# A change to a kernel

A Trainium2 kernel in raw Bass. Each change is traced through the code before it is run; then its result is given, and at the end why.

## The inputs

From the reference program:

~~~python
D_MODEL = 1024
BATCH = 1
SEQ = 256
DEPTH = 2
CHUNK = 64
NORM_EPS = 1e-6
A_HEAD_DIM = 64
A_WIDTH = D_MODEL // 2
A_HEADS = A_WIDTH // A_HEAD_DIM
A_DECAY_LORA = 64
A_ICLR_LORA = 64
A_VRES_LORA = 32
A_GATE_LORA = 128
A_GN_EPS = 64e-5
B_HEAD_DIM = 128
B_WIDTH = D_MODEL // 2
B_HEADS = B_WIDTH // B_HEAD_DIM
B_CONV = 4
EVEN_IN = 3 * A_WIDTH + 4 * B_WIDTH + 2 * B_HEADS
MIX_WIDTH = A_WIDTH + B_WIDTH
C_HEAD_DIM = 64
C_HEADS = D_MODEL // C_HEAD_DIM
C_WIDTH = C_HEADS * C_HEAD_DIM
C_WINDOW_CHUNKS = 8
C_MAX_REL = 256
D_FF = 4 * D_MODEL
PLE_DIM = 256
N_EVEN = (DEPTH + 1) // 2
N_ODD = DEPTH // 2
GRID_W = 64
CTX_LEN = 256
HEAD_DIM = 64
Q_BLOCK = 128
ROPE_THETA = 10000.0
EPS = 1e-6
MIX_HALF = D_MODEL // 2
NA_HEADS = MIX_HALF // HEAD_DIM
NA_WIN_R = 8
NA_WIN_C = 16
DA_VDIM = 2 * HEAD_DIM
DA_HEADS = MIX_HALF // DA_VDIM
GQA_Q_HEADS = MIX_HALF // HEAD_DIM
GQA_KV_HEADS = GQA_Q_HEADS // 4
HY_WIDTH = MIX_HALF
HY_EMB_DIM = 33
HY_FILTER_ORDER = 64
def setup_inputs(seed=0):
    out = dict(first_inputs(seed))
    for name, value in second_inputs(seed + 1).items():
        if name != "x":
            out[name + "_2"] = value
    return out
def setup_inputs(seed=0):
    import zlib
    import numpy as np
    out = dict(_drawn_inputs(seed))
    spreads = {}
    factors = {'rwkv_w1': 5.432,
     'rwkv_w2': 5.354,
     'rwkv_k_k': 3.618,
     'rwkv_ln_g': 2.963,
     'rwkv_ln_b': 6.437,
     'gdn_norm_g': 2.847,
     'attn_q_g': 8.0,
     'attn_k_g': 8.0,
     'ffn_conv_b_2': 8.0,
     'na_q_gain_2': 8.0,
     'na_k_gain_2': 8.0,
     'na_rpb_2': 200.0,
     'da_q_gain_2': 8.0,
     'da_k_gain_2': 8.0,
     'da_lambda_q1_2': 8.0,
     'da_lambda_k1_2': 6.979,
     'da_lambda_q2_2': 8.0,
     'da_lambda_k2_2': 8.0,
     'da_subln_gain_2': 6.721,
     'gqa_q_gain_2': 8.0,
     'gqa_k_gain_2': 8.0,
     'hy_conv_b_2': 5.446,
     'hy_freq_2': 8.0}
    for name, (base, spread) in spreads.items():
        noise = np.random.default_rng([zlib.crc32(name.encode()), seed]).standard_normal(out[name].shape)
        drawn = base * np.exp(spread * noise) if base else spread * noise
        out[name] = jnp.asarray(drawn.astype(out[name].dtype))
    for name, factor in factors.items():
        out[name] = (out[name] * factor).astype(out[name].dtype)
    return out
~~~

## The kernel

This version passes the check below. Parts that the changes do not touch are left out, as marked.

~~~python
from contextlib import ExitStack
import math
import numpy as np
import concourse.bass as bass
from concourse import mybir
ACT = mybir.ActivationFunctionType
ALU = mybir.AluOpType
AX = mybir.AxisListType
F32 = mybir.dt.float32
P = 128
D = 1024
KT = D // P
# ... lines 13 to 57 left out
def neighbour_table(rpb):
    c = np.arange(64)
    start = np.clip(c - 8, 0, 48)[:, None]
    inside = (c[None, :] >= start) & (c[None, :] < start + 16)
    off = np.clip(c[None, :] - c[:, None] + 15, 0, 30)
    rows = np.arange(4)
    t = rpb[:, (rows[None, :] - rows[:, None] + 7)[:, None, :, None], off[None, :, None, :]]
    t = np.where(inside[None, None, :, None, :], t, NEG).reshape(8, 2, P, SEQ)
    return np.ascontiguousarray(t.transpose(2, 1, 0, 3).reshape(P, -1), np.float32)
def hyena_constants():
    n = SEQ
    t = np.linspace(0.0, 1.0, n, dtype=np.float32)[:, None]
    w = 2.0 * math.pi * np.arange(n, dtype=np.float32)[:, None] / n
    f = np.linspace(1e-4, 15, 16, dtype=np.float32)[None, :]
    z = np.concatenate([t, np.cos(f * w), -np.sin(f * w)], -1)
    zt = np.zeros((P, n))
    zt[:33] = z.T
    deltas = np.linspace(math.log(1e-2) / 1.5, math.log(1e-2) / 0.3, 512, dtype=np.float32)
    decay = np.exp(-t * np.abs(deltas))
    back = decay.copy()
    back[0] = 0.0
    dec = np.concatenate([decay.reshape(2, P, 512), back.reshape(2, P, 512)], 0).transpose(1, 0, 2).reshape(P, -1)
    tt = np.arange(n)[:, None].astype(np.float64)
    ff = np.arange(n + 1)[None, :].astype(np.float64)
    ang = 2 * np.pi * tt * ff / (2 * n)
    fre, fim = np.cos(ang), -np.sin(ang)
    fwd = np.zeros((P, 2, 2 * n + P))
    turn = fim[:, :P].copy()
    turn[:, 0] = fre[:, n]
    fwd[:, :, :n] = fre[:, :n].reshape(2, P, n).transpose(1, 0, 2)
    fwd[:, :, n:2 * n] = fim[:, :n].reshape(2, P, n).transpose(1, 0, 2)
    fwd[:, :, 2 * n:] = turn.reshape(2, P, P).transpose(1, 0, 2)
    cf = np.full((n, 1), 2.0)
    cf[0] = 1.0
    ire = cf * fre[:, :n].T / (2 * n)
    iim = cf * fim[:, :n].T / (2 * n)
    iim[0] = fre[:, n] / (2 * n)
    inv = np.concatenate([ire.reshape(2, P, n), iim.reshape(2, P, n)], 0).transpose(1, 0, 2)
    return (np.ascontiguousarray(np.concatenate([zt, dec], 1), np.float32),
# ... lines 97 to 105 stand in the diff
                + [(f"pproj{i}", 2048)] + [(f"pgate{i}.{h}", 4096) for h in range(2)])
    def ffn(i):
        return ([(f"cup{i}.{n}", 4096) for n in range(11)]
                + [(f"cdown{i}.{s}.{h}.{n}", 4096 if n < 2 else 3072) for s in range(2 - i) for n in range(3) for h in range(2)])
    plan += mlp(0) + [(f"qkv{i}", 4096) for i in range(6)] + [(f"aout{i}", 4096) for i in range(2)] + mlp(1)
    plan += [(f"win{i}", 4096) for i in (3, 4, 0, 1, 2, 5)] + [(f"wout{i}", 4096) for i in range(2)] + ffn(0)
    plan += [("hin1", 4096), ("hfilter", 3 * 64 + 1024), ("hin2", 4096), ("gq", 4096), ("gkv", 8 * 256), ("hin0", 4096)]
    plan += [(f"oout{i}", 4096) for i in range(2)] + ffn(1)
    return plan
COLS = {}
def column_plan():
    at, out = 0, {}
    for name, n in (("mix0", 8), ("mix1", 8), ("ffn0", 8), ("ffn1", 8), ("mu_proj", 12), ("mu_keep", 12), ("mu_lora", 24),
                    ("w0", 4), ("a0", 4), ("k_k", 4), ("k_a", 4), ("r_k", 4), ("conv", 48), ("attn_q", 1), ("attn_k", 1),
                    ("c", 16), ("fconv_w0", 66), ("fconv_b0", 22), ("fconv_w1", 66), ("fconv_b1", 22),
                    ("na_q", 1), ("na_k", 1), ("da_q", 1), ("da_k", 1), ("lam", 4), ("subln", 1), ("gqa_q", 1), ("gqa_k", 1),
                    ("hconv_w", 36), ("hconv_b", 12), ("hb", 3), ("hfreq", 1), ("hskip", 4), ("bada0", 48), ("bada1", 48)):
        out[name] = (at, n)
        at += n
    return out, at
ROWS = (("ln_g", 512), ("ln_b", 512), ("gdn_g", 128), ("a_log", 4), ("dt", 4), ("ple0", 1024), ("ple1", 1024))
def row_plan():
    at, out = 0, {}
    for name, n in ROWS:
        out[name] = (at, n)
        at += n
    return out, at
LOADS = ("x0", "x1", "ident", "colp", "const", "start", "mix_rows", "ctx", "ple0", "rel", "ple1", "even", "bias", "odd", "rows", "gates")
CPLAN, NCOL = column_plan()
RPLAN, NROW = row_plan()
CONST = shape_constants()
KPLAN = {}
_at = 0
for _k, _v in CONST.items():
    KPLAN[_k] = (_at, _v.shape[1])
    _at += _v.shape[1]
NCONST = _at
class Steps:
    def __init__(self, eng, done, marks, by=1):
# ... lines 145 to 149 left out
    def wait_ge(self, sem, n):
        key = str(sem)
        if n > self.seen.get(key, 0):
            self.eng.wait_ge(sem, n)
            self.seen[key] = n
    def mark(self, *names):
        for name in names:
            self.marks[name] = (self.done, self.n)
def build(nc, T, out, counts):
    with ExitStack() as ctx:
# ... lines 160 to 184 left out
        SCW = sb("SCW", [P, KT, 54])[:, :, :]
# ... lines 186 to 217 left out
        def at(name):
            if name not in marks:
                unknown.add(name)
                return 0
            return marks[name][1]
# ... lines 223 to 250 left out
        def pe_feature_block(wname, label, tok=SEQ, kt=KT, tiles=4, act_of=None, m0=0, col=None, after=None):
# ... lines 252 to 255 left out
            for m in range(tiles):
# ... lines 257 to 264 left out
                elif m % per == per - 1:
# ... lines 266 to 269 left out
        def pe_token_blocks(wnames, kts, label, lhs, tiles=2):
# ... lines 271 to 273 left out
            for wname, kt in zip(wnames, kts):
                w = weight(wname)[:, 0:kt * 512].rearrange("p (k c) -> p k c", k=kt)
                for t in range(tiles):
# ... lines 277 to 282 left out
                    elif k0 + kt == total:
# ... lines 284 to 365 left out
        def dve_left_sums(label, n, a, S, bufs=2):
# ... lines 367 to 433 left out
        def pe_seven_rows(label, names, groups, S, T, act_of, n, seq=None, between={}):
# ... lines 435 to 477 left out
        def dve_row_sums(label, q, names, cols, S, which, prev=None):
# ... lines 479 to 608 left out
        def pe_head_norm(label, sq, n, which="head_ones"):
# ... lines 610 to 875 left out
        def pe_ada(j, b=None):
            q = j % 12
            ps = open_bank(f"ada{j}", b)
            w = weight(f"ada{j // 12}.{q}").rearrange("p (k c) -> p k c", k=KT)
            for k in range(KT):
                r = 32 * (k % 4)
                last = mm(ps[r:r + 32, :], SCW[:, k, 22 - 2 * q:54 - 2 * q], w[:, k, :], k < 4, k >= 4)
            weight_used(last, f"ada{j // 12}.{q}")
            pe.mark(f"ada{j}")
        def dve_ada(j):
            ps = full(dve, f"ada{j}")
            if j % 12 == 0:
                if j:
                    dve.wait_ge(tensor_done, at(f"mod{j // 12 - 1}"))
                nc.vector.tensor_copy(ADR, ps[:, :]).then_inc(vector_done, dve.one())
            else:
                dve.wait_ge(vector_done, dve.n)
                tt(ADR, ADR, ps[:, :], ALU.add).then_inc(vector_done, dve.one())
            dve.mark(f"read ada{j}", f"ada row{j}")
        def pe_mod(i):
            pe.wait_ge(vector_done, at(f"ada row{12 * i + 11}"))
            ps = open_bank(f"mod{i}")
            for m in range(4):
                last = mm(ps[:, 32 * m:32 * m + 32], ADR[:, m * P:(m + 1) * P], K("ada_sum"), True, True)
            last.then_inc(tensor_done, pe.one())
            pe.mark(f"mod{i}")
        def dve_mod(i):
            ps = full(dve, f"mod{i}")
            src = ps[:, 0:P].rearrange("p (m c) -> p m c", m=4)[:, :, 0:24].rearrange("p m (j s) -> p j m s", s=2)
            bias = C(f"bada{i}", 0, 48).rearrange("p (j m) -> p j m", m=4).unsqueeze(3).broadcast_to([P, 12, 4, 2])
            tt(MOD[:, i].rearrange("p (j m) s -> p j m s", m=4), src, bias, ALU.add).then_inc(vector_done, dve.one())
            dve.wait_ge(vector_done, dve.n)
            dve.mark(f"read mod{i}")
            for m in (1, 4):
                c = MOD[:, i, 8 * m:8 * m + 8, :]
                ts(c, c, 1.0, None, ALU.add).then_inc(vector_done, dve.one())
            dve.wait_ge(vector_done, dve.n)
            dve.mark(f"mod{i} ready")
        def pe_lora_up():
            pe.wait_ge(scalar_done, at("lora hid"))
            w = weight("lora_out")[:, 0:1536].rearrange("p (k c) -> p k c", k=3)
# ... lines 917 to 929 left out
            pe.mark("slot of lora_out")
# ... lines 931 to 959 left out
        def pe_bgate(t):
            if t == 0:
                state["block"] = weight("bgate").rearrange("p (k c) -> p k c", k=KT)
# ... lines 963 to 965 left out
            if t:
                weight_used(last, "bgate")
# ... lines 968 to 970 left out
        def pe_bab():
            w = weight("bab")[:, 0:64].rearrange("p (k c) -> p k c", k=KT)
# ... lines 973 to 976 left out
            weight_used(last, "bab")
# ... lines 978 to 1058 left out
        def pe_bchunk_in(c):
            t, r = c // 2, slice(64 * (c % 2), 64 * (c % 2) + 64)
            pe.wait_ge(vector_done, at(f"bstate{c - 1}"))
            ps = open_bank(f"vn{c}")
            for h in range(4):
                last = mm(ps[r, h * P:(h + 1) * P], WT[:, t * 4 + h, r], SB_[:, h, :], True, True)
            last.then_inc(tensor_done, pe.one())
            pe.mark(f"vn{c}")
            state["ob"] = open_bank(f"ob{c}")
            for h in range(4):
                mm(state["ob"][r, h * P:(h + 1) * P], QD[:, t * 4 + h, r], SB_[:, h, :], h == 0, False)
        def pe_bchunk_out(c):
            t, r = c // 2, slice(64 * (c % 2), 64 * (c % 2) + 64)
            pe.wait_ge(vector_done, at(f"vn out{c}"))
            if c < 3:
                ps = open_bank(f"dsb{c}")
                for h in range(4):
                    last = mm(ps[:, h * P:(h + 1) * P], KD[r, t * 4 + h, :], VNb[r, h * P:(h + 1) * P], True, True)
                last.then_inc(tensor_done, pe.one())
                pe.mark(f"dsb{c}")
            ps = state["ob"] if c > 0 else open_bank(f"ob{c}")
            for h in range(4):
                last = mm(ps[r, h * P:(h + 1) * P], QK[r, t * 4 + h, :], VNb[r, h * P:(h + 1) * P], c == 0, True)
            last.then_inc(tensor_done, pe.one())
            pe.mark(f"ob{c}")
        def pe_mix():
            pe_feature_block("rkv1", "raw k")
            w = weight("lora_in")[:, 0:2048].rearrange("p (k c) -> p k c", k=KT)
            pe.wait_ge(vector_done, at("lora mixed1"))
            ps = open_bank("lora")
            for k in range(KT):
                for i in range(2):
                    r = slice(64 * i, 64 * i + 64)
                    last = mm(ps[r, 0:SEQ], w[:, k, r], MIXED[i][:, k, :], k == 0, k == KT - 1)
            last.then_inc(tensor_done, pe.one())
            pe.mark("lora wa")
            pe.wait_ge(vector_done, at("lora mixed2"))
            for k in range(KT):
                last = mm(ps[:, SEQ:512], w[:, k, P:SEQ], MIXED[2][:, k, :], k == 0, k == KT - 1)
# ... lines 1098 to 1103 stand in the diff
            def spread_keys():
                pe.wait_ge(vector_done, at("kk inv"))
                ps = [open_bank(f"kk wide{g}") for g in range(4)]
                for g in range(4):
                    r = slice(32 * g, 32 * g + 32)
# ... lines 1109 to 1116 stand in the diff
                for t in range(2):
                    pe_turn(f"{n}{t}", [src[:, g, t * P:(t + 1) * P] for g in range(4)])
# ... lines 1119 to 1126 stand in the diff
                pe.wait_ge(scalar_done, at("vt out"))
                for t in range(2):
                    ps = open_bank(f"lv{t}")
                    for hd in range(8):
                        for r in HALF:
                            last = mm(ps[r, hd * 64:hd * 64 + 64], LAK[r, slot8(t, hd), :], VT[r, t, hd * 64:hd * 64 + 64], True, True)
                    last.then_inc(tensor_done, pe.one())
                    pe.mark(f"lv{t}")
            def bonus():
                pe.wait_ge(vector_done, at("rkr"))
                ps = open_bank("bonus")
                for t in range(2):
                    for g in range(4):
                        last = mm(ps[:, t * 8 + 2 * g:t * 8 + 2 * g + 2], TMP[:, g, t * P:(t + 1) * P], K("head_pick32")[:, 0:2], True, True)
                last.then_inc(tensor_done, pe.one())
                pe.mark("bonus")
            for k in range(1, 6):
# ... lines 1144 to 1149 stand in the diff
                    elif k == 2:
                        own_values()
                    else:
                        bonus()
                        pe_bab()
                elif k == 4:
# ... lines 1156 to 1176 stand in the diff
                ps = open_bank(f"u{t}")
                for hd in range(8):
                    for r in HALF:
                        last = mm(ps[r, hd * 64:hd * 64 + 64], XT1[r, slot8(t, hd), :], LVT[r, t, hd * 64:hd * 64 + 64], True, True)
                last.then_inc(tensor_done, pe.one())
                pe.mark(f"u{t}")
            ps = [open_bank(f"apt{i}") for i in range(2)]
            for t in range(2):
                for g in range(4):
                    for h, i in ((0, 0), (1, 1), (1, 0), (0, 1)):
                        hd, to = 2 * g + h, slice((4 * t + g) * CH, (4 * t + g + 1) * CH)
                        last = mm(ps[i][HALF[h], to], AT_[HALF[i], t, hd * 64:hd * 64 + 64], XT1[HALF[i], slot8(t, hd), :], True, True)
            last.then_inc(tensor_done, pe.one())
# ... lines 1190 to 1212 stand in the diff
                for h in range(4):
                    for r in HALF:
                        last = mm(ps[r, h * P:(h + 1) * P], XT2[r, t * 4 + h, :], CVV[r, (4 * t + h) * P:(4 * t + h + 1) * P], True, True)
                last.then_inc(tensor_done, pe.one())
                pe.mark(f"ub{t}")
            ps = [open_bank(f"wb{i}") for i in range(2)]
            for n in range(8):
                for i, r in enumerate(HALF):
                    last = mm(ps[i][:, n * CH:(n + 1) * CH], KBP[r, n, :], XT2[r, n, :], True, True)
            last.then_inc(tensor_done, pe.one())
            pe.mark("wb0", "wb1")
# ... lines 1224 to 1233 stand in the diff
                m = 2 * h + j
                activation(dst[:, m, :], ps[:, j * SEQ:(j + 1) * SEQ], ACT.Identity, scale=C("mu_keep", 4 * i + m)).then_inc(scalar_done, act.one())
            act.mark(f"kept {n}.{h}")
        def act_bq(j):
            ps = full(act, f"bq.{j}")
            for i in range(2):
                m = 2 * j + i
                activation(cv(m), ps[:, i * SEQ:(i + 1) * SEQ], ACT.Identity, scale=C("conv", 36 + m)).then_inc(scalar_done, act.one())
            act.mark(f"bq kept{j}")
        def act_mix():
            for h in range(2):
                act_keep("k", 1, KF, h)
            ps = full(act, "lora")
            activation(LH[64:P, 0, :], ps[64:P, 0:SEQ], ACT.Copy).then_inc(scalar_done, act.one())
            activation(LH[0:64, 0, :], ps[0:64, 0:SEQ], ACT.Tanh).then_inc(scalar_done, act.one())
            activation(LH[:, 1, :], ps[:, SEQ:512], ACT.Sigmoid).then_inc(scalar_done, act.one())
            act.mark("read lora", "lora hid")
            act.wait_ge(vector_done, at("vn"))
            activation(SQK, VN1, ACT.Square).then_inc(scalar_done, act.one())
            act.mark("kk sq")
            act_keep("r", 0, R, 0)
            for h in range(2):
                ps = full(act, f"lora up0.{h}")
                for j in range(2):
                    m = 2 * h + j
                    activation(TMP[:, m, :], ps[:, j * SEQ:(j + 1) * SEQ], ACT.Sigmoid, bias=C("w0", m)).then_inc(scalar_done, act.one())
                act.mark(f"read lora up0.{h}")
            act.mark("lora sig0")
            for h in range(2):
                ps = full(act, f"lora up1.{h}")
                for j in range(2):
                    m = 2 * h + j
                    activation(AV[:, m, :], ps[:, j * SEQ:(j + 1) * SEQ], ACT.Sigmoid, bias=C("a0", m)).then_inc(scalar_done, act.one())
                act.mark(f"read lora up1.{h}")
            act.mark("lora sig1")
            for t in range(2):
                copy_out(act, f"gate a{t}", GA[:, t, :])
            ps = full(act, "kk ss")
            activation(INVK, ps[:, 0:SEQ], ACT.Sqrt, bias=K("eps")).then_inc(scalar_done, act.one())
# ... lines 1273 to 1291 left out
            for k in range(1, 6):
# ... lines 1293 to 1314 left out
                if k == 4:
# ... lines 1316 to 1321 left out
                    act.mark("v silu")
# ... lines 1323 to 1437 left out
            dve.wait_ge(vector_done, dve.n)
            tt(YA, YA, GA, ALU.mult).then_inc(vector_done, dve.one())
            dve.mark("ya src")
        def dve_bchunk_in(c):
            t, r = c // 2, slice(64 * (c % 2), 64 * (c % 2) + 64)
            if c == 0:
                nc.vector.tensor_copy(VNb[r, :], UB[r, t, :]).then_inc(vector_done, dve.one())
            else:
                ps = full(dve, f"vn{c}")
                tt(VNb[r, :], UB[r, t, :], ps[r, :], ALU.subtract).then_inc(vector_done, dve.one())
                dve.mark(f"read vn{c}")
            dve.mark(f"vn out{c}")
        def dve_bchunk_out(c):
            t, rb = c // 2, 64 * (c % 2)
            r = slice(rb, rb + 64)
            if c < 3:
                ps = full(dve, f"dsb{c}")
                dve.wait_ge(vector_done, dve.n)
                if c == 0:
                    nc.vector.tensor_copy(SB_, k4(ps[:, :])).then_inc(vector_done, dve.one())
                else:
                    for h in range(4):
                        stt(SB_[:, h, :], SB_[:, h, :], EG[:, 4 * t + h, rb + 63:rb + 64], ps[:, h * P:(h + 1) * P],
                            ALU.mult, ALU.add).then_inc(vector_done, dve.one())
                dve.mark(f"read dsb{c}", f"bstate{c}")
            copy_out(dve, f"ob{c}", YB[r, t, :], lambda ps: ps[r, :])
        def dve_mix():
            dve.wait_ge(vector_done, dve.n)
            tt(SHIFT[:, :, 1:SEQ], HT[:, :, 0:SEQ - 1], HT[:, :, 1:SEQ], ALU.subtract).then_inc(vector_done, dve.one())
            ts(SHIFT[:, :, 0:1], HT[:, :, 0:1], -1.0, None, ALU.mult).then_inc(vector_done, dve.one())
            dve.wait_ge(vector_done, dve.n)
            for i in range(3):
                for k in range(KT):
                    stt(MIXED[i][:, k, :], SHIFT[:, k, :], C("mu_lora", 8 * i + k), HT[:, k, 0:SEQ], ALU.mult, ALU.add).then_inc(vector_done, dve.one())
                dve.mark(f"lora mixed{i}")
            for h in range(2):
                dve_mixed("k", 1, KF, h)
            dve.wait_ge(vector_done, dve.n)
# ... lines 1476 to 1481 stand in the diff
            for g in range(4):
                nc.vector.tensor_tensor_scan(WI[:, g, :], K("carry"), TMP[:, g, :], 0.0, ALU.mult, ALU.add).then_inc(vector_done, dve.one())
            dve.wait_ge(vector_done, dve.n)
            tt(KK, WI, TMP, ALU.subtract).then_inc(vector_done, dve.one())
            dve.wait_ge(vector_done, dve.n)
            dve.mark("cw")
            dve.wait_ge(scalar_done, at("kk root"))
            nc.vector.reciprocal(INVK, INVK).then_inc(vector_done, dve.one())
            dve.mark("kk inv")
            dve.wait_ge(scalar_done, at("lora sig1"))
            for g in range(4):
                ts(TMP[:, g, :], AV[:, g, :], 1.0, C("k_a", g), ALU.subtract, ALU.mult).then_inc(vector_done, dve.one())
            dve.wait_ge(vector_done, dve.n)
            stt(KF, TMP, 1.0, KF, ALU.add, ALU.mult).then_inc(vector_done, dve.one())
            dve_mixed("r", 0, R, 1)
            for g in range(4):
                ps = full(dve, f"kk wide{g}")
                tt(VN1[:, g, :], VN1[:, g, :], ps[:, 0:SEQ], ALU.mult).then_inc(vector_done, dve.one())
                dve.mark(f"read kk wide{g}")
            dve.wait_ge(scalar_done, at("decays"))
            dve.wait_ge(vector_done, dve.n)
            stt(KK, KK, -1.0, VN1, ALU.mult, ALU.mult).then_inc(vector_done, dve.one())
            tt(AV, AV, VN1, ALU.mult).then_inc(vector_done, dve.one())
            dve.wait_ge(vector_done, dve.n)
            for g in range(4):
                stt(TMP[:, g, :], R[:, g, :], C("r_k", g), KF[:, g, :], ALU.mult, ALU.mult).then_inc(vector_done, dve.one())
            tt(AV, AV, WN, ALU.mult).then_inc(vector_done, dve.one())
            dve.wait_ge(vector_done, dve.n)
# ... lines 1510 to 1525 stand in the diff
                    dve_conv(2 * k - 2)
                if k < 5:
# ... lines 1528 to 1533 stand in the diff
                        dve.mark("lak ready")
                elif k == 4:
                    dve.wait_ge(scalar_done, at("ab out"))
                    dve.wait_ge(loaded["start"], at("rows 1c"))
                    tt(b3(ZZ), b3(ZZ), rows(DTr, 2), ALU.add).then_inc(vector_done, dve.one())
                    dve.wait_ge(vector_done, dve.n)
                    stt(ZN, ZZ, -1.0, ZZ, ALU.mult, ALU.min).then_inc(vector_done, dve.one())
                    dve.mark("z")
                else:
                    dve.wait_ge(scalar_done, at("softplus"))
                    stt(ZZ, ZZ, 0.0, ZN, ALU.max, ALU.add).then_inc(vector_done, dve.one())
                    dve.wait_ge(vector_done, dve.n)
                    stt(b3(GTt), b3(ZZ), -1.0, rows(ALr, 2), ALU.mult, ALU.mult).then_inc(vector_done, dve.one())
                    dve.wait_ge(vector_done, dve.n)
                    nc.vector.tensor_copy(GW, bc(GTt, [P, 8, P])).then_inc(vector_done, dve.one())
# ... lines 1549 to 1559 stand in the diff
                if k < 3:
                    dve_mask(*(("mrb", MRB, "own_upto"), ("mrk", MRK, "own_upto"))[k - 1])
                if k == 4:
                    dve.wait_ge(scalar_done, at("bqk root"))
# ... lines 1564 to 1572 stand in the diff
                    stt(cv(o + c), cv(o + c), gain, ps[:, a:a + SEQ], ALU.mult, ALU.mult).then_inc(vector_done, dve.one())
# ... lines 1574 to 1581 stand in the diff
            for i in range(2):
                copy_out(dve, f"apt{i}", APT.rearrange("p g (t i c) -> p i t g c", t=2, i=2)[:, i],
                         lambda ps: ps[:, :].rearrange("p (t g c) -> p t g c", t=2, g=4))
            dve.wait_ge(vector_done, dve.n)
            dve_chunk_in(0)
            copy_out(dve, "gc", GC, lambda ps: ps[:, 0:8])
            dve.wait_ge(vector_done, dve.n)
            for t in range(2):
                ps = k4(full(dve, f"gcb{t}")[:, :])
                for r in HALF:
                    tt(DT[r, 4 * t:4 * t + 4, :], ps[r, :, r], bc(GC[r, 4 * t:4 * t + 4], [CH, 4, CH]), ALU.subtract).then_inc(vector_done, dve.one())
            dve.wait_ge(vector_done, dve.n)
            ts(DT, DT, 0.0, None, ALU.min).then_inc(vector_done, dve.one())
            dve.mark("gcb in")
            dve.wait_ge(scalar_done, at("decay"))
            stt(LT2, own(full(dve, "kkb"), 8), -1.0, DT, ALU.mult, ALU.mult).then_inc(vector_done, dve.one())
            dve.mark("read kkb")
            dve.wait_ge(vector_done, dve.n)
            tt(LT2, LT2, BB, ALU.mult).then_inc(vector_done, dve.one())
            dve.wait_ge(vector_done, dve.n)
            dve_inverse_first("gdn", 0, LT2, XT2, XI2)
# ... lines 1603 to 1611 stand in the diff
            k8, v8 = KTQ.rearrange("p k (a c) -> p k a c", a=2), CVV.rearrange("p (a c) -> p a c", a=8)
            def wide(ap):
                return ap.rearrange("p (k a) -> p k a", a=2).unsqueeze(3).broadcast_to([P, 4, 2, P])
            def k42(ap):
                return ap.rearrange("p (k a) c -> p k a c", a=2)
            for k in range(1, 6):
                if k < 5:
                    dve_masked("gdn", k + 1, 0, MASKED2, LT2)
                if k < 4:
# ... lines 1621 to 1627 stand in the diff
                else:
# ... lines 1629 to 1637 stand in the diff
                elif k == 2:
                    dve.wait_ge(scalar_done, at("kv out"))
                    tt(v8, v8, bc(BETA, [P, 8, P]), ALU.mult).then_inc(vector_done, dve.one())
                    tt(k42(KBP), k8, wide(BEG), ALU.mult).then_inc(vector_done, dve.one())
                elif k == 3:
                    tt(k42(KD), k8, wide(KDS), ALU.mult).then_inc(vector_done, dve.one())
                    for t in range(2):
                        tt(QD[:, 4 * t:4 * t + 4, :], CVQK[:, 0:4, t * P:(t + 1) * P], EG[:, 4 * t:4 * t + 4, :], ALU.mult).then_inc(vector_done, dve.one())
                elif k == 4:
                    dve_y_centre()
                    dve_y_var()
            for t in range(2):
                copy_out(dve, f"ub{t}", UB[:, t, :])
            for i, r in enumerate(HALF):
                copy_out(dve, f"wb{i}", WT[:, :, r], lambda ps: own(ps, 8))
            dve.wait_ge(vector_done, dve.n)
            for c in range(4):
                dve_bchunk_in(c)
                if c == 1:
# ... lines 1657 to 1666 stand in the diff
            y = YB.rearrange("p t (h c) -> p (t h) c", h=4)
            tt(SQ8, y, y, ALU.mult).then_inc(vector_done, dve.one())
            dve.wait_ge(vector_done, dve.n)
            nc.vector.tensor_reduce(INV2, SQ8, AX.X, ALU.add).then_inc(vector_done, dve.one())
            dve.mark("ob sq")
            dve.wait_ge(scalar_done, at("ob root"))
            nc.vector.reciprocal(INV2, INV2).then_inc(vector_done, dve.one())
            dve.wait_ge(vector_done, dve.n)
            tt(y, y, bc(INV2, [P, 8, P]), ALU.mult).then_inc(vector_done, dve.one())
            dve.wait_ge(vector_done, dve.n)
            tt(y, y, rows(NG, 8), ALU.mult).then_inc(vector_done, dve.one())
            dve.wait_ge(vector_done, dve.n)
            tt(YB, YB, GB, ALU.mult).then_inc(vector_done, dve.one())
            dve.mark("yb src")
            dve_mod(1)
        def pe_norm_sum(label, tiles):
            pe.wait_ge(scalar_done, at(label + " sq"))
            ps = open_bank(f"{label} ss")
            for q, a, src in tiles:
                last = mm(ps[32 * q:32 * q + 32, a:a + src.shape[-1]], K("head_pick32"), src, True, True)
            last.then_inc(tensor_done, pe.one())
            pe.mark(f"{label} ss")
        def act_norm_root(label, inv):
            ps = full(act, f"{label} ss")
            activation(inv, ps[:, :], ACT.Sqrt, bias=K("eps"), scale=1.0 / 64).then_inc(scalar_done, act.one())
            act.mark(f"read {label} ss", f"{label} root")
        def dve_norm_inverse(label, inv):
            dve.wait_ge(scalar_done, at(f"{label} root"))
            nc.vector.reciprocal(inv, inv).then_inc(vector_done, dve.one())
            dve.mark(f"{label} inv")
        def pe_norm_spread(label, inv):
            pe.wait_ge(vector_done, at(f"{label} inv"))
            ps = [open_bank(f"{label} wide{c}") for c in range(4)]
            for c in range(4):
                r = slice(32 * c, 32 * c + 32)
                last = mm(ps[c][:, :], K("head_sel")[r, :], inv[r, :], True, True)
            last.then_inc(tensor_done, pe.one())
            pe.mark(*[f"{label} wide{c}" for c in range(4)])
        def dve_norm_apply(label, places):
# ... lines 1706 to 1723 left out
                dve.mark(f"read rot {label}{b // 2}")
            tt(Q, Q, rows(rc[:, 0, :], n), ALU.mult).then_inc(vector_done, dve.one())
            dve.wait_ge(vector_done, dve.n)
            tt(Q, Q, tmp[:, 0:n, :], ALU.add).then_inc(vector_done, dve.one())
            dve.mark(f"{label} rotated")
        def keep_and_square(label, dst, sq, view=None):
            ps = full(act, label)
            s = ps[:, :] if view is None else view(ps)
            activation(dst, s, ACT.Copy).then_inc(scalar_done, act.one())
            activation(sq, s, ACT.Square).then_inc(scalar_done, act.one())
            act.mark("read " + label)
        def dve_add(label, h, tiles, gate=None):
            for t in tiles:
                ps = full(dve, f"{label}{h}.{t}")
                dst = X[:, t, h * 512:(h + 1) * 512]
                if gate is None:
                    tt(dst, dst, ps[:, :], ALU.add).then_inc(vector_done, dve.one())
                else:
                    tt(junk512, ps[:, :], gate(t)[:, h * 512:(h + 1) * 512], ALU.mult).then_inc(vector_done, dve.one())
                    dve.wait_ge(vector_done, dve.n)
                    tt(dst, dst, junk512, ALU.add).then_inc(vector_done, dve.one())
                    dve.wait_ge(vector_done, dve.n)
                dve.mark(f"read {label}{h}.{t}")
        def pe_start():
            pe.wait_ge(vector_done, at("fill zero"))
            pe_fill(12, ADR[:, 0:P])
            pe.wait_ge(loaded["ident"], at("ident in"))
            for t in range(2):
                pe_turn_tile("mix0", t, XN1)
                if t == 0:
                    pe_fill(3, ADR[:, 0:P])
            pe.wait_ge(vector_done, at("mix0 ready 1"))
        def act_start():
            act.wait_ge(vector_done, at("ada zero"))
            activation(SM[:, 254:255], SCW[:, 0, 0:1], ACT.Sqrt).then_inc(scalar_done, act.one())
            for t in range(2):
                act.wait_ge(loaded[f"x{t}"], at(f"x{t} in"))
                act.wait_ge(loaded["ident"], at("ident in"))
                act_rms("mix0", t, four(JK0[:, t, :]))
            act.wait_ge(loaded["colp"], at("colp in"))
            activation(SCW[:, :, 22:24], C("c", 0, 16).rearrange("p (k s) -> p k s", s=2), ACT.Silu).then_inc(scalar_done, act.one())
            act.wait_ge(vector_done, at("kept ready"))
        def dve_start():
            nc.vector.memset(ADR[:, 0:P], 0.0).then_inc(vector_done, dve.one())
            dve.mark("fill zero")
            nc.vector.memset(SCW, 0.0).then_inc(vector_done, dve.one())
            dve.mark("ada zero", "mix0 x0", "mix0 x1")
            for t in range(2):
                dve_unit("mix0", t, four(XN1[:, t, :]))
            dve.wait_ge(loaded["colp"], at("colp in"))
            for t in range(2):
                dve_turned("mix0", t, lambda t: C("mix0", 0, 8))
            for n in ("attn_q", "na_q", "da_q", "gqa_q"):
                ts(C(n), C(n), 0.125, None, ALU.mult).then_inc(vector_done, dve.one())
            ts(C("mu_keep", 0, 12), C("mu_keep", 0, 12), -1.0, 1.0, ALU.mult, ALU.add).then_inc(vector_done, dve.one())
            dve.mark("kept ready")
            ts(C("subln"), C("subln"), 1.0 - (0.8 - 0.6), None, ALU.mult).then_inc(vector_done, dve.one())
        def act_eout():
            for h in range(2):
                if h == 1:
                    act.wait_ge(vector_done, at("ob sq"))
                    activation(INV2, INV2, ACT.Sqrt, bias=K("eps"), scale=1.0 / P).then_inc(scalar_done, act.one())
                    act.mark("ob root")
                for t in range(2):
                    n = f"ymix turned {t}.{h}"
                    ps = full(act, n)
                    activation(HT[:, 4 * h:4 * h + 4, t * P:(t + 1) * P], k4(ps[:, :]), ACT.Copy).then_inc(scalar_done, act.one())
                    act.mark("read " + n)
            act_gate_rows()
        def dve_eout():
            pass
        def pe_eout():
            ws, pss = [], {}
            for h, (Y, src) in enumerate(((YA, "ya src"), (YB, "yb src"))):
                pe.wait_ge(vector_done, at(src))
                for t in range(2):
                    pe_turn(f"ymix turned {t}.{h}", [Y[:, t, i * P:(i + 1) * P] for i in range(4)])
                if h == 0:
                    pe_mod(1)
                for t in range(2):
                    pe.wait_ge(scalar_done, at(f"read ymix turned {t}.{h}"))
                for t in range(2):
# ... lines 1806 to 2259 left out
        def act_ffn(i, S):
# ... lines 2261 to 2267 left out
            def silu(m, j):
# ... lines 2269 to 2277 left out
            for m in range(2):
                silu(m, m)
            todo, last = [], 1
            joined = None
            for p in range(5):
                l = f"cup{i} {p}"
                for q in range(len(cup_groups[i])):
# ... lines 2285 to 2287 left out
                    for x in todo[:len(todo) // 2]:
                        silu(*x)
                    act_seven_copy(l, q, 5, CM5)
                    for x in todo[len(todo) // 2:]:
                        silu(*x)
# ... lines 2293 to 2299 left out
            for x in todo:
                silu(*x)
# ... lines 2302 to 3089 left out
def lay_out(a):
# ... lines 3091 to 3097 left out
    def cols(prefix, w, at=0):
# ... lines 3099 to 3103 left out
    put("bgate", w[:, 3072:3584])
    put("bab", w[:, 3584:3592])
    put("lora_in", np.concatenate([f["rwkv_w1"][0], f["rwkv_a1"][0], f["rwkv_g1"][0]], 1))
    up = np.zeros((P, 1536), np.float32)
    up[:64, 0:512], up[64:, 512:1024], up[:, 1024:] = f["rwkv_w2"][0], f["rwkv_a2"][0], f["rwkv_g2"][0]
    blocks["lora_out"] = up
    cols("eout", f["even_w_out"][0])
    for i in range(2):
# ... lines 3112 to 3117 left out
        cols(f"ada{i}.", f["w_ada_2"][i])
# ... lines 3119 to 3139 left out
    plan = weight_plan()
    W = np.zeros((len(plan), P, SLOT), np.float32)
    for i, (name, n) in enumerate(plan):
# ... lines 3143 to 3167 left out
    for name, (at, n) in CPLAN.items():
# ... lines 3169 to 3194 left out
~~~

## The check

Each version is built for the chip and then run in the instruction-level simulator with its race detector on. The run must end, and the outputs must be finite and agree with the reference within bounds. A version can fail by a data race, a semaphore race, a deadlock, NaN or inf, wrong values, a read of memory that it has not written, or a refusal by the build. The simulator fills memory that was never written with NaN and refuses most reads of bytes that still belong to an earlier tile.

## Change 1, to the kernel above

~~~diff
--- before.py
+++ after.py
@@ -97,9 +97,9 @@
             np.ascontiguousarray(np.concatenate([fwd.reshape(P, -1), inv.reshape(P, -1)], 1), np.float32))
 def weight_plan():
     plan = []
-    plan += [("rkv1", 4096), ("lora_in", 8 * 256), ("rkv0", 4096), ("lora_out", 3 * 512), ("rkv2", 4096)]
     ada = [(f"ada{j // 12}.{j % 12}", 4096) for j in range(24)]
-    plan += ada[0:3] + [("bqkv0", 4096), ada[3], ("bqkv1", 4096), ada[4], ("bqkv2", 4096), ("bab", 64), ("bgate", 4096)] + ada[5:]
+    plan += [("rkv1", 4096), ("lora_in", 8 * 256), ada[0], ("rkv0", 4096), ("lora_out", 3 * 512), ("rkv2", 4096)]
+    plan += ada[1:4] + [("bqkv0", 4096), ada[4], ("bqkv1", 4096), ada[5], ada[6], ("bqkv2", 4096), ada[7], ("bab", 64), ("bgate", 4096)] + ada[8:]
     plan += [(f"eout{i}", 4096) for i in range(2)]
     def mlp(i):
         return ([(f"up{i}.{n}", 4096) for n in range(8)] + [(f"down{i}.{h}.{n}", 4096) for n in range(4) for h in range(2)]
@@ -1098,6 +1098,7 @@
             last.then_inc(tensor_done, pe.one())
             pe.mark("lora", "slot of lora_in")
             pe.wait_ge(loaded["const"], at("const in"))
+            pe_ada(0)
             pe_half_block("rkv0", "raw r", 0, 0)
             pe_lora_up()
             pe_half_block("rkv0", "raw r", 1, 0)
@@ -1109,8 +1110,9 @@
                     last = mm(ps[g][:, 0:SEQ], K("head_sel")[r, :], INVK[r, :], True, True)
                 last.then_inc(tensor_done, pe.one())
                 pe.mark(*[f"kk wide{g}" for g in range(4)])
+                pe_ada(1)
             pe_feature_block("rkv2", "raw v", after={0: spread_keys})
-            pe_ada(0)
+            pe_ada(2)
             pe.wait_ge(vector_done, at("tilde"))
             pe_scores("lt", AV, KK)
             for n, src in (("at", KK), ("bt", AV), ("kt", KF)):
@@ -1119,8 +1121,7 @@
             pe.wait_ge(vector_done, at("v mixed"))
             for t in range(2):
                 pe_turn(f"vt{t}", [VF[:, g, t * P:(t + 1) * P] for g in range(4)])
-            pe_ada(1)
-            pe_ada(2)
+            pe_ada(3)
             pe_half_block("bqkv0", "bq", 0, 0)
             def own_values():
                 pe.wait_ge(vector_done, at("lak ready"))
@@ -1144,6 +1145,8 @@
                 for g in range(2):
                     pe_lx("rwkv", k, g, MASKED1, XI1)
                 if k < 4:
+                    if k > 1:
+                        pe_ada(2 * k + 1)
                     pe_half_block(f"bqkv{k - 1}", "bq", 1, 4 * (k - 1))
                     if k == 1:
                         pe_scores("lak", KF, KK)
@@ -1156,21 +1159,20 @@
                     pe_bgate(1)
                     pe_bnorm_sum()
                 else:
-                    pe_ada(7)
+                    pe_ada(10)
                     pe_bnorm_spread()
                 for g in range(2):
                     pe_xlx("rwkv", k, g, LX1, XT1)
                 if k < 3:
-                    pe_ada(k + 2)
+                    pe_ada(2 * k + 2)
                     pe_scores(*(("mrb", AV, R), ("mrk", KF, R))[k - 1])
                     pe_half_block(f"bqkv{k}", "bq", 0, 4 * k)
                 elif k == 3:
                     pe_bgate(0)
-                    pe_ada(5)
+                    pe_ada(8)
                 elif k == 4:
-                    pe_ada(6)
-            pe_ada(8)
-            pe_ada(9)
+                    pe_ada(9)
+            pe_ada(11)
             for g in range(2):
                 pe.wait_ge(vector_done, at(f"rwkv 6.{g} X"))
             for t in range(2):
@@ -1190,23 +1192,23 @@
             pe.mark("apt0", "apt1")
             pe_decay()
             pe_bscores()
-            pe_ada(10)
+            pe_ada(12)
             pe_chunk_out(0)
-            pe_ada(11)
+            pe_ada(13)
             for k in range(1, 6):
                 pe_lx("gdn", k, 0, MASKED2, XI2)
                 if k < 4:
                     pe_chunk_in(k)
                 else:
-                    pe_ada(2 * k + 7)
+                    pe_ada(2 * k + 9)
                 pe_xlx("gdn", k, 0, LX2, XT2)
                 if k == 1:
                     pe_mod(0)
                 if k < 4:
                     pe_chunk_out(k)
-                    pe_ada(11 + k)
-                else:
-                    pe_ada(2 * k + 8)
+                    pe_ada(13 + k)
+                elif k == 4:
+                    pe_ada(18)
             pe.wait_ge(vector_done, at("gdn ready"))
             for t in range(2):
                 ps = open_bank(f"ub{t}")
@@ -1224,10 +1226,8 @@
             for c in range(4):
                 if c > 0:
                     pe_bchunk_in(c)
-                pe_ada((19, 20, 22, 23)[c])
+                pe_ada(20 + c)
                 pe_bchunk_out(c)
-                if c == 1:
-                    pe_ada(21)
         def act_keep(n, i, dst, h):
             ps = full(act, f"raw {n}.{h}")
             for j in range(2):
@@ -1476,6 +1476,7 @@
             for g in range(4):
                 ts(VN1[:, g, :], KF[:, g, :], C("k_k", g), None, ALU.mult).then_inc(vector_done, dve.one())
             dve.mark("vn")
+            dve_ada(0)
             dve_mixed("r", 0, R, 0)
             dve.wait_ge(scalar_done, at("lora sig0"))
             dve.wait_ge(loaded["const"], at("const in"))
@@ -1510,16 +1511,16 @@
             tt(KF, KF, WN, ALU.mult).then_inc(vector_done, dve.one())
             tt(R, R, WI, ALU.mult).then_inc(vector_done, dve.one())
             dve.mark("rkr", "tilde")
+            dve_ada(1)
             for h in range(2):
                 dve_mixed("v", 2, VF, h)
             dve.mark("v mixed")
-            dve_ada(0)
+            dve_ada(2)
             dve.wait_ge(scalar_done, at("lt out"))
             for g in range(2):
                 dve_inverse_first("rwkv", g, LT1, XT1, XI1)
                 dve_masked("rwkv", 1, g, MASKED1, LT1)
-            dve_ada(1)
-            dve_ada(2)
+            dve_ada(3)
             dve_conv(0)
             for k in range(1, 6):
                 if 1 < k < 4:
@@ -1528,6 +1529,8 @@
                     for g in range(2):
                         dve_masked("rwkv", k + 1, g, MASKED1, LT1)
                 if k < 4:
+                    if k > 1:
+                        dve_ada(2 * k + 1)
                     dve_conv(2 * k - 1)
                     if k == 1:
                         dve_mask("lak", LAK, "own_before")
@@ -1549,11 +1552,11 @@
                     nc.vector.tensor_copy(BW, bc(BETA, [P, 8, CH])).then_inc(vector_done, dve.one())
                     dve.mark("g wide")
                 if k == 5:
-                    dve_ada(7)
+                    dve_ada(10)
                 for g in range(2):
                     dve_grow("rwkv", k, g, XI1, XT1)
                 if k < 3:
-                    dve_ada(k + 2)
+                    dve_ada(2 * k + 2)
                 if k < 5:
                     for g in range(2):
                         dve_flip("rwkv", k, g, XI1, XT1)
@@ -1564,9 +1567,9 @@
                     nc.vector.reciprocal(INVG, INVG).then_inc(vector_done, dve.one())
                     dve.mark("bqk inv")
                 if k == 3:
-                    dve_ada(5)
+                    dve_ada(8)
                 elif k == 4:
-                    dve_ada(6)
+                    dve_ada(9)
             for c in range(4):
                 ps = full(dve, f"bqk wide{c}")
                 for o, gain, a in ((0, P ** -0.5, 0), (4, 1.0, SEQ)):
@@ -1574,8 +1577,7 @@
                 dve.mark(f"read bqk wide{c}")
             dve.wait_ge(scalar_done, at("v silu"))
             dve.mark("bqk normed")
-            dve_ada(8)
-            dve_ada(9)
+            dve_ada(11)
             dve.wait_ge(scalar_done, at("lv out"))
             for t in range(2):
                 copy_out(dve, f"u{t}", PU[:, t, :])
@@ -1603,9 +1605,9 @@
             tt(QK, own(full(dve, "qkb"), 8), DT, ALU.mult).then_inc(vector_done, dve.one())
             dve.mark("read qkb")
             dve_masked("gdn", 1, 0, MASKED2, LT2)
-            dve_ada(10)
+            dve_ada(12)
             dve_chunk_out(0)
-            dve_ada(11)
+            dve_ada(13)
             dve.wait_ge(scalar_done, at("gcb exp"))
             tt(BEG, BEG, BETA, ALU.mult).then_inc(vector_done, dve.one())
             nc.vector.tensor_copy(KDS, DT[:, :, CH - 1]).then_inc(vector_done, dve.one())
@@ -1621,7 +1623,7 @@
                     dve.wait_ge(vector_done, dve.n)
                     dve_chunk_in(k)
                 else:
-                    dve_ada(2 * k + 7)
+                    dve_ada(2 * k + 9)
                 dve_grow("gdn", k, 0, XI2, XT2)
                 if k < 5:
                     dve_flip("gdn", k, 0, XI2, XT2)
@@ -1629,9 +1631,9 @@
                     dve.mark("gdn ready")
                 if k < 4:
                     dve_chunk_out(k)
-                    dve_ada(11 + k)
-                else:
-                    dve_ada(2 * k + 8)
+                    dve_ada(13 + k)
+                elif k == 4:
+                    dve_ada(18)
                 if k == 1:
                     dve_mod(0)
                     tt(QK, QK, rows(K("own_upto"), 8), ALU.mult).then_inc(vector_done, dve.one())
@@ -1657,10 +1659,8 @@
                     dve_y_affine()
                 if c == 2:
                     dve_y_out()
-                dve_ada((19, 20, 22, 23)[c])
+                dve_ada(20 + c)
                 dve_bchunk_out(c)
-                if c == 1:
-                    dve_ada(21)
                 if c == 0:
                     dve_y_scale()
                 dve.wait_ge(vector_done, dve.n)
~~~

### Trace

1. Diff by hunk.
 - `weight_plan`: `ada[0]` moves before `rkv0`; `ada[1:4]` follows `rkv2`; ada4 to ada7 are interleaved with bqkv0 to bqkv2; the rest start at ada8.
 - `pe_mix` head: `pe_ada(0)` after the wait on `const in`. It touches SCW, one weight slot and one PSUM bank.
 - `spread_keys`: adds `pe_ada(1)`; after rkv2 comes `pe_ada(2)`; after the vt turns comes `pe_ada(3)`.
 - PE rwkv loop: ada 4 to 10, with ada11 after it. Then 12 and 13; the gdn loop has 14 to 19; the chunks have `20 + c`.
 - `dve_mix`: `dve_ada(0)` after `vn`, `dve_ada(1)` after `tilde`, then 2 and 3, and matching renumbering later. Each touches ADR and `vector_done`.

2. Weight order, by hand. PE asks for rkv1, lora_in, ada0, rkv0, lora_out, rkv2 (ada1 inside), ada2, ada3, bqkv0. At k=1: ada4, bqkv1. At k=2: ada5 (2*2+1), second half of bqkv1, ada6, bqkv2. At k=3: ada7, second half of bqkv2, bab, bgate, ada8. At k=4: ada9. At k=5: ada10. Then 11, 12, 13. First requests match the new plan string `ada[4], bqkv1, ada[5], ada[6], bqkv2, ada[7], bab, bgate`, followed by `ada[8:]`. ada1 frees its slot before rkv2 does, and the slot bookkeeping is not printed. bqkv1 already spanned an ada before the change.

3. The gdn loop: k=1, 2, 3 give `13 + k` = 14, 15, 16. k=4 gives 2*4+9 = 17, then 18. k=5 gives 19. Chunks give 20, 21, 22, 23. DVE runs the same numbers in the same order, so every ada of 0 to 23 is opened once and read once. `pe_mod(0)` at gdn k=1 waits for `ada row11`, which DVE marks before the gdn phase. `dve_ada(12)` needs `at("mod0")` before it overwrites ADR. Is there a cycle here?

4. PE issues `pe_ada(12)`, `pe_chunk_out(0)`, `pe_ada(13)`, then in k=1 `pe_lx`, `pe_chunk_in(1)`, `pe_ xlx`, and only then `pe_mod(0)`. DVE runs `dve_masked("gdn", 1, ...)`, then `dve_ada(12)`, and that waits: `dve.wait_ge(tensor_done, at(f"mod{j // 12 - 1}"))`. So DVE stops at `dve_ada(12)` until PE has executed `pe_mod(0)`. Before it, PE must pass `pe_xlx("gdn", 1, ...)`, whose LX2 comes from the copied product of `pe_lx`, and `pe_chunk_in(1)`, whose state comes from DVE. DVE calls `dve_chunk_out(0)` after `dve_ada(12)`, and `dve_chunk_in(1)` later still.

5. Could `pe_chunk_in(1)` proceed without DVE? The body is left out, but the DVE side calls `dve_chunk_out(0)` and then `dve_chunk_in(k)` to carry the recurrence. The printed sibling `pe_bchunk_in(c)` waits for `bstate{c - 1}`, which `dve_bchunk_out` writes. In the earlier placement, `dve_ada(12)` stood at k=1 after `dve_chunk_out(1)`, directly before `dve_mod(0)`: `dve_ada(11 + k)` = 12. PE's `pe_mod(0)` preceded `pe_chunk_out(1)`, and DVE reached ada12 having served all earlier needs, so that placement was acyclic. The new one puts the mod0 wait before `dve_chunk_out(0)`, while `pe_mod(0)` has not moved.

6. The loop can also be checked through a printed dependency. `pe_xlx("gdn", 1)` precedes `pe_mod(0)` on the in-order PE queue. `pe_chunk_in(1)` consumes the rwkv state left by chunk 0, produced under DVE's `dve_chunk_out(0)`. DVE cannot reach that, since `dve.wait_ge(tensor_done, at("mod0"))` blocks its stream. `marks` gives mod0 a `tensor_done` count after the PE increments of `pe_lx`, `pe_chunk_in(1)` and `pe_xlx`, and those increments cannot arrive. The helper bodies for rwkv chunks are unseen, so the certainty rests on the recurrence named by the calls. Finding: DVE waits on mod0, and PE waits on DVE before mod0.

7. SCW at `pe_ada(0)`. Its writer is `activation(SCW[:, :, 22:24], ... ACT.Silu)` in `act_start`, issued after both `act_rms` calls. `pe_ada` prints no wait on `scalar_done`. Formerly `pe_lora_up`, with `pe.wait_ge(scalar_done, at("lora hid"))`, came before ada0 and covered the Silu by count. Now PE's printed waits before ada0 are `fill zero`, `ident in`, `mix0 ready 1`, `lora mixed1`, `lora mixed2`, `const in`, and whatever sits in `pe_turn_tile`, `weight` and `open_bank`. `dve_mix` marks `lora mixed2` before `dve_mixed("k")`, with no ACT wait past rms in the printed lines.

8. Could `open_bank` cover it? The first ACT reads after the Silu are of raw k, two and one banks before `lora`. Reuse of a raw k bank three opens later is unlikely with eight banks, though its lines are not printed. Queues of different engines are ordered only by semaphores, as the Trainium skill's architecture page states. So the Silu write and the PE read are unordered on the printed lines: a race on SBUF.

9. Banks near `spread_keys`: raw v.0, four kk wide, ada1, raw v.1, ada2 make eight. DVE reads kk wide, then marks `tilde`, then ada1, then raw v. PE's later opens come after the `tilde` wait, and ada1 was already issued, so nothing circular arises there. `dve_ada(0)` overwrites ADR, which `pe_fill` read; `full` waits for ada0's later count on in-order matmuls, and that closes it.

10. Ranking. The SCW race lies in the first microseconds of `pe_mix`. The mod0 cycle lies in the gdn phase, is structural, and stops every schedule that gets there. A race detector reports during the run, so the race would be met first, unless the build looks for cycles beforehand; in raw Bass the printed code shows no such builder check. The cycle, however, is certain on every schedule once reached, since PE needs chunk 0's DVE output before mod0, whereas the race depends on an unseen `open_bank` or `weight` wait being absent and on timing: the Silu is likely long done by the time 64 rkv1 matmuls and the lora products have run. Ranked by certainty over possibility, the forecast is that the run stops, with DVE held at `mod0` and PE held before `pe_mod(0)`.

Verdict before the run: it deadlocks (chance of passing: 4 in 100).

### Result

The version failed with a data race.

~~~text
RaceCondition: Single-core race (core 0)
READ(SCW) without proper synchronization with prior op WRITE(SCW) which is Activation instruction #6, but this READ is only synchronized with Activation instructions through #5.
Prior Instruction I-7366 : ACT Activation wait:S[loaded_colp]>=16 out=[dt.float32@SCW_set+22:[[432, 128], [54, 8], [1, 2]]] in=[dt.float32@CP_set+150:[[505, 128], [1, 16]], 0, 1, 0] func=ActivationFunctionType.Silu  update:S[scalar_done]++1
Current Instruction I-518 :  PE Matmult wait:S[slot_loaded2]>=16 out=[dt.float32@bank7_set:[[512, 32], [1, 512]]] in=[dt.float32@ring_set+8192:[[12288, 128], [1, 512]], dt.float32@SCW_set+22:[[432, 128], [1, 32]]] start_tensor_calc=True stop_tensor_calc=False tile_size=(128, 32) tile_position=(0, 0) 
~~~

## Trying a fix

Step 7 holds: ACT instruction #6 is its Silu write of SCW columns 22 to 23, I-518 the first pe_ada(0) matmul, covered through #5 only. A mark after the Silu and a PE wait supply the order. The mod0 cycle of steps 4 to 6 is mended too.

~~~diff
--- before.py
+++ after.py
@@ -1099,4 +1099,5 @@
             pe.mark("lora", "slot of lora_in")
             pe.wait_ge(loaded["const"], at("const in"))
+            pe.wait_ge(scalar_done, at("ada cond"))
             pe_ada(0)
             pe_half_block("rkv0", "raw r", 0, 0)
@@ -1193,4 +1194,5 @@
             pe_decay()
             pe_bscores()
+            pe_mod(0)
             pe_ada(12)
             pe_chunk_out(0)
@@ -1203,6 +1205,4 @@
                     pe_ada(2 * k + 9)
                 pe_xlx("gdn", k, 0, LX2, XT2)
-                if k == 1:
-                    pe_mod(0)
                 if k < 4:
                     pe_chunk_out(k)
@@ -1606,4 +1606,5 @@
             dve.mark("read qkb")
             dve_masked("gdn", 1, 0, MASKED2, LT2)
+            dve_mod(0)
             dve_ada(12)
             dve_chunk_out(0)
@@ -1636,5 +1637,4 @@
                     dve_ada(18)
                 if k == 1:
-                    dve_mod(0)
                     tt(QK, QK, rows(K("own_upto"), 8), ALU.mult).then_inc(vector_done, dve.one())
                 elif k == 2:
@@ -1763,4 +1763,5 @@
             act.wait_ge(loaded["colp"], at("colp in"))
             activation(SCW[:, :, 22:24], C("c", 0, 16).rearrange("p (k s) -> p k s", s=2), ACT.Silu).then_inc(scalar_done, act.one())
+            act.mark("ada cond")
             act.wait_ge(vector_done, at("kept ready"))
         def dve_start():
~~~

The wait counts the Silu, so every pe_ada read of SCW follows it; ACT needs no PE result to reach it. Both mod0 halves now precede ada 12, after row 11 is complete, so the ADR overwrite no longer waits on later PE work and the mod0 bank is read in opening order. The risks are the bank rotation shifted by one up to the old place, an unseen alias of MOD, and left-out slot bookkeeping around ada1 inside rkv2. Chance of passing: 77 in 100.

The patched version passed the check.

The run confirms that a wait on the Silu's count closes the race, and it shows no further fault in the patched version, which was not run on a chip. The patch cures the race: for the race it adds only the missing order, and it takes back no line of the ada schedule. Moving both mod0 halves was not tested alone, so neither the cycle nor its mending is proven. PE now meets the `ada row11` wait before ada 12.

## Why change 1 failed

The deciding rule, engines ordered only through semaphores, is stated by the Trainium skill's architecture page. Before the change `pe_ada(0)` followed `pe_lora_up()`, whose `pe.wait_ge(scalar_done, at("lora hid"))` names a later ACT count and so covered the Silu.

A chip has the same hazard: an early read takes the memset zeros, or partly written columns, and spoils the modulation. How often timing would expose it is not run.

The trace in hindsight. Step 10 went wrong. Steps 7 and 8 had found the exact pair, yet step 10 called the race something that "depends on an unseen `open_bank` or `weight` wait being absent and on timing". A race detector checks ordering, not whether the Silu is "likely long done", and the step itself said that the race is met first. The printed move of `pe_ada(0)` ahead of `pe_lora_up()` and its `lora hid` wait carried the case.

The "64 rkv1 matmuls" is likely miscounted too: four tiles by `KT` = 8 gives 32, though the loop body is left out.

Step 2 is wrong that "bqkv1 already spanned an ada before the change". In the old loop only the next round's `pe_lx` calls stand between its two halves; the new `pe_ada(5)` is the first ada there.

Step 6 overstates that PE's increments before mod0 "cannot arrive". The `pe_lx` input is masked before `dve_ada(12)`, so that product can likely finish; the block is at `pe_chunk_in(1)`, likely waiting for chunk 0's result.

The second fault, DVE held on mod0 before `dve_chunk_out(0)`, is likely real, but no run reached it unmended. The patched version does not have it: `pe_mod(0)` now precedes `pe_ada(12)`, and its one printed wait is on `ada row11`, which DVE marks earlier.

To carry over. When an instruction is moved earlier on its engine's queue, list the waits it used to stand behind and check that each operand's writer, here a one-time ACT write in the start code, is still covered by a semaphore count. A race found this way is not to be discounted because the writer has probably finished.
